# A change to a kernel

A Trainium2 kernel in raw Bass. Each change is traced through the code before it is run; then its result is given, and at the end why.

## The inputs

From the reference program:

~~~python
D_MODEL = 2048
BATCH = 1
SEQ = 256
DEPTH = 1
CHUNK = 64
N_META = 16
LEFT_PAD = CHUNK - N_META
Q_BLOCK = 128
MLA_HEADS = 16
Q_LORA = 512
KV_LORA = 512
QK_NOPE = 128
QK_ROPE = 64
V_HEAD = 128
MLA_WIDTH = MLA_HEADS * V_HEAD
MLA_SCALE = (QK_NOPE + QK_ROPE) ** -0.5
RET_HEADS = 8
RET_DK = 256
RET_DV = 256
RET_WIDTH = RET_HEADS * RET_DV
ROPE_BASE = 10000.0
IN_SIZES = (Q_LORA, KV_LORA, QK_ROPE, RET_HEADS * RET_DK, RET_HEADS * RET_DK, RET_WIDTH, RET_WIDTH, D_MODEL, D_MODEL)
IN_WIDTH = sum(IN_SIZES)
N_GROUPS = 4
EXPERTS_PER_GROUP = 8
N_EXPERTS = N_GROUPS * EXPERTS_PER_GROUP
TOP_K = 2
D_FF_EXPERT = 512
MOE_BLOCK = 128
ALPHA = (2.0 * DEPTH) ** 0.25
BETA = (8.0 * DEPTH) ** -0.25
LN_EPS = 1e-5
kernel_name = 'hybrid_mla_retention_hmoe_deepnorm'
_drawn_inputs = setup_inputs
def setup_inputs(seed: int = 0) -> dict:
    key = jax.random.key(seed)
    ks = jax.random.split(key, 24)
    f32 = jnp.float32
    def nrm(k, shape, scale):
        return jax.random.normal(k, shape, f32) * scale
    return {
        'x': nrm(ks[0], (BATCH, SEQ, D_MODEL), 1.0),
        'meta': nrm(ks[1], (N_META, D_MODEL), 1.0),
        'ln_in_g': 1.0 + nrm(ks[2], (D_MODEL,), 0.02),
        'ln_in_b': nrm(ks[3], (D_MODEL,), 0.02),
        'w_in': nrm(ks[4], (DEPTH, D_MODEL, IN_WIDTH), D_MODEL ** -0.5),
        'w_uq': nrm(ks[5], (DEPTH, Q_LORA, MLA_HEADS * (QK_NOPE + QK_ROPE)), Q_LORA ** -0.5),
        'w_ukv': nrm(ks[6], (DEPTH, KV_LORA, MLA_HEADS * (QK_NOPE + V_HEAD)), KV_LORA ** -0.5),
        'cq_g': 1.0 + nrm(ks[7], (DEPTH, Q_LORA), 0.02),
        'ckv_g': 1.0 + nrm(ks[8], (DEPTH, KV_LORA), 0.02),
        'ret_gn_g': 1.0 + nrm(ks[9], (DEPTH, RET_WIDTH), 0.02),
        'w_pa': nrm(ks[10], (DEPTH, MLA_WIDTH, D_MODEL), BETA * MLA_WIDTH ** -0.5),
        'w_pb': nrm(ks[11], (DEPTH, RET_WIDTH, D_MODEL), BETA * RET_WIDTH ** -0.5),
        'w_out': nrm(ks[12], (DEPTH, D_MODEL, D_MODEL), BETA * D_MODEL ** -0.5),
        'ln1_g': 1.0 + nrm(ks[13], (DEPTH, D_MODEL), 0.02),
        'ln1_b': nrm(ks[14], (DEPTH, D_MODEL), 0.02),
        'w_group': nrm(ks[15], (DEPTH, D_MODEL, N_GROUPS), D_MODEL ** -0.5),
        'b_group': nrm(ks[16], (DEPTH, N_GROUPS), 0.01),
        'w_expert': nrm(ks[17], (DEPTH, D_MODEL, N_EXPERTS), D_MODEL ** -0.5),
        'b_expert': nrm(ks[18], (DEPTH, N_EXPERTS), 0.01),
        'w1': nrm(ks[19], (DEPTH, N_EXPERTS, D_MODEL, D_FF_EXPERT), D_MODEL ** -0.5),
        'w3': nrm(ks[20], (DEPTH, N_EXPERTS, D_MODEL, D_FF_EXPERT), D_MODEL ** -0.5),
        'w2': nrm(ks[21], (DEPTH, N_EXPERTS, D_FF_EXPERT, D_MODEL), BETA * D_FF_EXPERT ** -0.5),
        'ln2_g': 1.0 + nrm(ks[22], (DEPTH, D_MODEL), 0.02),
        'ln2_b': nrm(ks[23], (DEPTH, D_MODEL), 0.02),
    }
def setup_inputs(seed=0):
    import zlib
    import numpy as np
    out = dict(_drawn_inputs(seed))
    spreads = {}
    factors = {'w_uq': 2.671,
     'cq_g': 8.0,
     'ckv_g': 8.0,
     'ret_gn_g': 32.166,
     'b_expert': 16.603,
     'ln2_g': 22.495,
     'ln2_b': 22.981,
     'b_group': 40.806}
    for name, (base, spread) in spreads.items():
        noise = np.random.default_rng([zlib.crc32(name.encode()), seed]).standard_normal(out[name].shape)
        drawn = base * np.exp(spread * noise) if base else spread * noise
        out[name] = __import__('jax').numpy.asarray(drawn.astype(out[name].dtype))
    for name, factor in factors.items():
        out[name] = (out[name] * factor).astype(out[name].dtype)
    return out
~~~

## The kernel

This version passes the check below. Parts that the changes do not touch are left out, as marked.

~~~python
from contextlib import ExitStack
import concourse.bass as bass
from concourse import mybir
F32 = mybir.dt.float32
F32R = mybir.dt.float32r
I32 = mybir.dt.int32
U32 = mybir.dt.uint32
ALU = mybir.AluOpType
ACT = mybir.ActivationFunctionType
AXX = mybir.AxisListType.X
P = 128
D_MODEL = 2048
KD = D_MODEL // P
N_META = 16
SEQ = 256
TT = SEQ // P
# ... lines 17 to 33 left out
N_EXP = N_GROUPS * PER_GROUP
FF = 512
KF = FF // P
SLOTS = 64
# ... lines 38 to 46 left out
N_KV = N_KR + 1
N_Q = N_KV + MLA_PAIRS
# ... lines 49 to 54 left out
def need(eng, sem, value):
    if not isinstance(value, int) or value > 0:
        eng.wait_ge(sem, value)
class Chain:
    def __init__(self, eng, sem):
        self.eng, self.sem, self.count, self.shift = eng, sem, 0, 0
    def after(self, ins):
        ins.then_inc(self.sem, 1)
        self.count += 1
        self.eng.wait_ge(self.sem, self.count + self.shift)
# ... lines 65 to 69 left out
def moe_trunk(nc, ins, out):
# ... lines 71 to 73 left out
    def place(name, shape, at, dtype=F32):
        size = 4
        for s in shape[1:]:
            size *= s
        assert base + at + size <= end, (name, base + at + size, end)
        return nc.alloc_sbuf_tensor_at(name, shape, dtype, offset=base + at)
    def sem(name):
        return ctx.enter_context(nc.semaphore(name))
    with ctx:
# ... lines 83 to 91 left out
        mrg = place("mrg", [P, TT, D_MODEL], 165888)
# ... lines 93 to 135 left out
        K0 = 204800
        ident = place("ident", [P, P], K0)
# ... lines 138 to 163 left out
        ps = ctx.enter_context(nc.psum_tensor("ps", [P, 8, 512], F32))
# ... lines 165 to 235 left out
        def rows(w, u, c0, width=512):
            return w[512 * u:512 * (u + 1), bass.ds(c0, width)].rearrange("(k p) n -> p k n", p=P)
# ... lines 238 to 246 left out
        PAIRS = N_EXP // 2
        SCRATCH_ROWS = 2 * SEQ
        OUTSIDE = 4 * SCRATCH_ROWS
        RING_AT = (32768, 49152, 0, 16384, 114688, 163840)
# ... lines 251 to 253 left out
        xs = place("xs", [P, TT, KD, P], 98304)
# ... lines 255 to 260 left out
        wr = place("wr", [P, KD, N_GROUPS + N_EXP], 199680)
        g1t = place("g1t", [P, KD], 201984)
        b1t = place("b1t", [P, KD], 202048)
        lgt = place("lgt", [N_GROUPS + N_EXP, SEQ], 199680)
        gwr = place("gwr", [P, KD, N_GROUPS + N_EXP], 202112)
        wsum = place("wsum", [P, 2, N_GROUPS + N_EXP], 204416)
        wsumb = place("wsumb", [P, 2, N_GROUPS + N_EXP], K0 + 3968)
        lraw = place("lraw", [P, TT, N_GROUPS + N_EXP], K0 + 4256)
        negmu = place("negmu", [P, TT], K0 + 4576)
# ... lines 270 to 276 stand in the diff
        ab = place("ab", [P, 2, FF], M0)
        sg = place("sg", [P, 4 * SLOTS], M0 + 4096)
        hv = place("hv", [P, KF, SLOTS], M0 + 5120)
        zeros = place("zeros", [P, 4 * SLOTS], 182272)
        pg = place("pg", [P, TT, 2 * SLOTS], M0 + 5120 + 1024)
# ... lines 282 to 299 left out
        before = place("before", [P, P], K0 + 3072)
        fold = place("fold", [P, SLOTS], K0 + 3584)
        order = place("order", [P, N_EXP], K0 + 3840)
        brt = place("brt", [P, N_GROUPS + N_EXP], K0 + 7616)
        nxf = place("nxf", [1, 4], K0 + 5664)
        nxi = place("nxi", [1, 4], K0 + 5696, I32)
# ... lines 306 to 313 stand in the diff
        s_h1 = sem("s_h1")
        s_ws = sem("s_ws")
        s_wsp = sem("s_wsp")
        s_wsc = sem("s_wsc")
        s_co = sem("s_co")
# ... lines 319 to 324 stand in the diff
        s_r1 = sem("s_r1")
        s_r2 = sem("s_r2")
        s_asg = sem("s_asg")
# ... lines 328 to 338 left out
        s_hm = sem("s_hm")
# ... lines 340 to 342 left out
        s_hp = sem("s_hp")
        s_hxh = sem("s_hxh")
        s_hxl = sem("s_hxl")
        s_pg = sem("s_pg")
        s_gt = sem("s_gt")
        s_xg = sem("s_xg")
        s_xgl = sem("s_xgl")
# ... lines 350 to 357 left out
        s_stc = sem("s_stc")
        s_own = sem("s_own")
# ... lines 360 to 372 left out
        w1, w3, w2 = ins["w1"][0], ins["w3"][0], ins["w2"][0]
# ... lines 374 to 389 left out
        def done(eng, turn, x):
            eng.wait_ge(s_used2, 24 * turn + x + 1)
        def body(first):
            return [*range(4), *range(4, 20)] if first else [*range(-4, 20)]
        def step(x, first):
            return x if first and x < 4 else x + 4
# ... lines 396 to 402 stand in the diff
        def sync_experts(sp):
            def load(turn, x, to, src):
                n = unit_no(turn, x)
                if n is None or n >= RING2:
                    done(sp, turn, x + LOAD2 - 1 - RING2)
                elif n < 4:
                    sp.wait_ge(s_ob, 2 * RET_PAIRS + 1)
                elif n < 8:
                    sp.wait_ge(s_wused, N_UNITS)
# ... lines 412 to 434 stand in the diff
                else:
                    down(turn, 12, 2 * p)
                    up(turn, 16, w3, 2 * p + 1)
            def one_round(turn, rounds):
                pair(turn, 0, first=True)
                with sp.Fori(1, PAIRS - 1) as p:
                    pair(turn + p, p)
                pair(turn + PAIRS - 1, PAIRS - 1, last=True)
                down(turn + PAIRS - 1, 20, N_EXP - 1)
                sp.wait_ge(s_all, rounds)
                for t in range(TT):
                    for r in range(2):
                        if isinstance(turn, int):
# ... lines 448 to 455 stand in the diff
            with sp.If(more > 0):
                with sp.Fori(0, more) as r:
                    sp.wait_ge(s_yy, TT * (r + 1))
                    one_round(PAIRS * (r + 1), r + 2)
            sp.dma_start(ln2g[:, :], ins["ln2_g"].broadcast_to([P, D_MODEL])).then_inc(s_ln2, 16)
            sp.dma_start(ln2b[:, :], ins["ln2_b"].broadcast_to([P, D_MODEL])).then_inc(s_ln2b, 16)
# ... lines 462 to 467 left out
        def stage_constants(pool):
# ... lines 469 to 481 left out
            nc.gpsimd.iota(tokm[:, :], [[P, TT]], -OUTSIDE, 1,
                           allow_small_or_imprecise_dtypes=True).then_inc(s_tok, 1)
        def pool_experts(pool):
            def scatter(filled, par):
                pool.wait_ge(s_h1, TT)
                pool.wait_ge(s_ye[par], filled)
# ... lines 488 to 498 stand in the diff
                if not isinstance(rounds, int):
                    pool.wait_ge(s_used2, 24 * PAIRS * rounds - 4)
                nc.gpsimd.tensor_tensor(marks[:, 5:6], half[:, 0:1], half[:, 0:1], ALU.mult).then_inc(s_all, 1)
            pairs(1, PAIRS)
# ... lines 503 to 509 left out
        def scalar_experts(act):
            def hi(turn, x):
# ... lines 512 to 514 left out
                if isinstance(turn, int) and 24 * turn + x <= HELD:
                    act.wait_ge(s_wused, N_UNITS)
                else:
# ... lines 518 to 524 stand in the diff
            def copy_up(turn, x, j, v):
                done(act, turn, x)
                need(act, s_hm, j)
                nc.scalar.activation(ab[:, v, :].rearrange("q (c p) -> q c p", c=KF),
                                     ps[:, v, :].rearrange("q (p c) -> q c p", c=KF),
                                     ACT.Copy).then_inc((s_ac, s_bc)[v], 1)
            def sigmoid(j):
                act.wait_ge(s_hm, j + 1)
                nc.scalar.activation(sg[:, :], ps[:, 6, 0:4 * SLOTS], ACT.Sigmoid).then_inc(s_sg, 1)
            def outputs(turn, x, j, par, before_):
# ... lines 535 to 537 left out
                nc.scalar.activation(yall[r, :].rearrange("p (b c) -> p b c", b=4), ps[r, 2:6, :],
                                     ACT.Copy, scale=wsc[r, par:par + 1]).then_inc(s_yc, 1)
            def last_outputs(turn):
                for c in range(2):
# ... lines 542 to 547 left out
                    nc.scalar.activation(yall[r, h].rearrange("p (b c) -> p b c", b=2), ps[r, b:b + 2, :],
                                         ACT.Copy, scale=wsc[r, 1:2]).then_inc((s_yh, s_yc)[c], 1)
            def pair(turn, par, first=False, early=None, last=False, rounds=None):
                for x in body(first):
# ... lines 552 to 572 left out
                    if k == (23 if last else 19):
                        outputs(turn, x, 2 * turn, 0, turn)
                    if k == 20 and last:
                        sigmoid(2 * turn + 1)
# ... lines 577 to 585 stand in the diff
            def one_round(turn, rounds, early=None):
                if not early:
                    for q in range(GQ):
# ... lines 589 to 593 left out
                with act.Fori(1, PAIRS // 2 - 1) as i:
# ... lines 595 to 605 left out
            for t in range(TT):
                act.wait_ge(s_h1, t + 1)
                nc.scalar.activation(xs[:, t, :, :], mrg[:, t, :].rearrange("q (p k) -> q k p", k=KD),
                                     ACT.Copy).then_inc(s_xs, 1)
# ... lines 610 to 625 left out
        def vector_experts(dve, own):
# ... lines 627 to 638 left out
            def stream(t):
                nc.vector.scalar_tensor_tensor(mrg[:, t, :], mrg[:, t, :], rstd[:, t:t + 1], ln1b[:, :], ALU.mult,
                                               ALU.add).then_inc(s_h1, 1)
            def gathered_rest(g, par, q, bank=None):
                dve.wait_ge(s_xg, GQ * g + q + 1)
                k = slice(4 * q, 4 * q + 4)
                nc.vector.tensor_tensor(xg[:, par, k, :, SLOTS:2 * SLOTS],
                                        ps[:, bank or 7 - q % 2, :].rearrange("p (k a s) -> p k a s", k=4, a=2),
                                        xg[:, par, k, :, 0:SLOTS].bitcast(F32), ALU.subtract).then_inc(s_xgl, 1)
# ... lines 648 to 684 left out
            own.after(nc.vector.scalar_tensor_tensor(r1[:, :, :], oh1[:, :, :], -4e30, r1[:, :, :], ALU.mult, ALU.add))
            first_max(r1[:, :, :], E, oh2[:, :, :], r2[:, :, :], rs[:, 8:10])
            routed.extend(range(begun + 1, own.count))
            nc.vector.tensor_tensor(asg[:, :, :], oh1[:, :, :], oh2[:, :, :], ALU.add).then_inc(s_asg, 1)
            dve.wait_ge(s_asg, 1)
            own.after(nc.vector.tensor_scalar(r1[:, :, :], asg[:, :, :], -1000.0, 1000.0, ALU.mult, ALU.add))
            dve.wait_ge(s_rank, 1)
            pr = ps[:, 6:8, 0:E]
# ... lines 693 to 704 stand in the diff
            nc.vector.tensor_reduce(rs[:, 18:19], r2[:, :, :].rearrange("p t e -> p (t e)"), AXX, ALU.max).then_inc(s_mxr, 1)
            lo(0, 2)
            for q in range(2, GQ):
# ... lines 708 to 719 left out
            def combine_weights():
# ... lines 721 to 732 left out
                own.after(nc.vector.tensor_tensor(rs[:, 16:18], ex[:, :, 0], ex[:, :, 1], ALU.add))
# ... lines 734 to 737 left out
                own.after(nc.vector.tensor_tensor(r2[:, :, :], oh2[:, :, :], ex[:, :, 1:2].broadcast_to([P, TT, E]), ALU.mult))
                own.after(nc.vector.tensor_tensor(wd[:, :, :, 0], wt[:, :, :], r2[:, :, :], ALU.add))
                dve.wait_ge(s_tok, 1)
# ... lines 741 to 747 stand in the diff
                ranks = rk_[:, :, bass.ds(2 * p, 2)].unsqueeze(3).broadcast_to([P, TT, 2, 2 * SLOTS])
                nc.vector.tensor_tensor(pd[:, :, :, :], slots, ranks, ALU.is_equal)
                nc.vector.tensor_copy(wdc[:, :, :, :], wd[:, :, bass.ds(2 * p, 2), :]).then_inc(s_pd, 1)
# ... lines 751 to 753 left out
            def product(j, par, before_):
# ... lines 755 to 763 left out
                nc.vector.tensor_tensor(hv[:, :, :], hv[:, :, :], b, ALU.mult).then_inc(s_hp, 1)
            def hidden_split(j, to=hx):
                dve.wait_ge(s_hp, j + 1)
# ... lines 767 to 770 left out
            def choices(t, rounds):
                for r in range(2):
                    dve.wait_ge(s_y[2 * t + r], 16 * rounds)
                nc.vector.tensor_tensor(acc[:, t, :], acc[:, t, :], yrow[:, t, 1, :], ALU.add).then_inc(s_yy, 1)
            def last_rest(turn, rounds):
                for c in range(2):
                    dve.wait_ge((s_yh, s_yc)[c], (rounds, 2 * turn + 2)[c])
# ... lines 778 to 782 left out
            def output_rest(j, par):
# ... lines 784 to 786 left out
                nc.vector.scalar_tensor_tensor(y, ps[r, 2:6, :], wsc[r, par:par + 1], y, ALU.mult,
                                               ALU.add).then_inc(s_ye[par], 1)
            def pair(turn, p, par, first=False, early=None, last=False):
                for x in body(first):
# ... lines 791 to 802 stand in the diff
                        early[k == 10]()
# ... lines 804 to 822 stand in the diff
                        lo(turn, x)
                pair(turn, 0, 0, first=True, early=early)
                if early:
                    dve.wait_ge(s_nx, 1)
                    more = dve.value_load(nxi[0:1, 0:1], min_val=0, max_val=ROUNDS - 1)
                with dve.Fori(0, PAIRS // 2 - 1) as i:
                    pair(turn + 1 + 2 * i, 1 + 2 * i, 1)
                    pair(turn + 2 + 2 * i, 2 + 2 * i, 0)
                pair(turn + PAIRS - 1, PAIRS - 1, 1, last=True)
# ... lines 832 to 836 left out
            with dve.If(more > 0):
                with dve.Fori(0, more) as r:
                    nc.vector.tensor_scalar_add(rk_[:, :, :], rk_[:, :, :], -float(SLOTS)).then_inc(s_next, 1)
# ... lines 840 to 847 left out
            def normal(t, c):
                h = slice(D_MODEL // 2 * c, D_MODEL // 2 * (c + 1))
                nc.vector.scalar_tensor_tensor(acc[:, t, h], acc[:, t, h], rstd[:, t:t + 1], ln2b[:, h], ALU.mult,
                                               ALU.add).then_inc(s_fin, 1)
# ... lines 852 to 855 left out
            nc.vector.scalar_tensor_tensor(acc[:, 0, 1536:], ps[:, FINAL_BANK[0][3], :], ALPHA, acc[:, 0, 1536:],
                                           ALU.mult, ALU.add).then_inc(s_acc, 1)
            dve.wait_ge(s_acc, 1)
            for c in range(4):
                collect(1, c)
                s = nc.vector.bn_stats(bst[:, 1, c, :], acc[:, 1, 512 * c:512 * (c + 1)])
                if c == 1:
                    dve.wait_ge(s_sum, 1)
                    nc.vector.tensor_scalar_mul(negmu[:, 0:1], mv[:, 0, 0:1], -1.0 / D_MODEL).then_inc(s_mean, 1)
# ... lines 865 to 869 left out
            nc.vector.tensor_scalar(var[:, 0:1], mv[:, 0, 1:2], 1.0 / D_MODEL, EPS, ALU.mult, ALU.add).then_inc(s_var, 1)
# ... lines 871 to 883 left out
        def tensor_experts(pe, turn_stream, logits):
# ... lines 885 to 893 left out
            for t in range(TT):
                m = nc.tensor.transpose(ps[:, 1, (N_GROUPS + N_EXP) * t:(N_GROUPS + N_EXP) * (t + 1)],
                                        lgt[:, P * t:P * (t + 1)], ident[0:N_GROUPS + N_EXP, 0:N_GROUPS + N_EXP])
# ... lines 897 to 900 left out
                keep_warm(1)
            pe.wait_ge(s_asg, 1)
            nc.tensor.matmul(ps[:, 6, 0:N_EXP], before[:, :], asg[:, 0, :], start=True, stop=True)
# ... lines 904 to 914 stand in the diff
                        m = nc.tensor.matmul(ps[:, bank, P * b:P * (b + 1)], xs[:, t, 4 * q + b, :], pg[:, t, :],
                                             start=t == 0, stop=t == 1, skip_group_check=True)
                m.then_inc(s_gt, 1)
            def unit(turn, x, pairs_, start, stop):
# ... lines 919 to 924 left out
                for i, (o, s, c) in enumerate(pairs_):
                    st, sp_ = (start and (i == 0 or not one)), (stop and (i == 3 or not one))
                    if raw:
                        m = nc.tensor.matmul(o, s.bitcast(F32), raw_of(turn, x)[:, c:c + 512], start=st, stop=sp_,
                                             skip_group_check=True)
                    else:
                        nc.tensor.matmul(o, s, wh2[:, x % HELD, c:c + 512], start=st, stop=False, skip_group_check=True)
                        m = nc.tensor.matmul(o, s, wl_of(turn, x)[:, c:c + 512], start=False, stop=sp_,
                                             skip_group_check=True)
                m.then_inc(s_used2, 1)
            def up(turn, x, u, v, par, a):
                o = ps[:, v, :]
# ... lines 937 to 943 stand in the diff
                for s, v in waits:
                    need(pe, s, v)
                for v in range(2):
                    for f in range(KF):
# ... lines 948 to 953 stand in the diff
                m.then_inc(s_hm, 1)
            def pair(turn, par, first=False, early=False, last=False, rounds=None):
                for x in body(first):
                    k = step(x, first)
                    j = 2 * turn
                    if early and k < 4:
                        pe.wait_ge(s_xgl, k + 1)
                    elif k == 0:
                        pe.wait_ge(s_xgl, GQ * turn + GQ)
                    if k == 0:
                        need(pe, s_ac, j)
                    if early and k == 8:
                        pe.wait_ge(s_mxr, 1)
                        nc.tensor.transpose(ps[0:1, 5, 0:P], rs[:, 18:19], ident[:, :]).then_inc(s_mxt, 1)
# ... lines 968 to 982 left out
                    if k < 4:
                        up(turn, x, u, 0, par, 0)
                    elif k < 8 or (20 <= k if last else 16 <= k < 20):
                        down(turn, x, u)
                    elif k < 12:
                        up(turn, x, u, 1, par, 0)
                    elif k < 16:
                        up(turn, x, u, 0, par, 1)
                    else:
# ... lines 992 to 1001 stand in the diff
                        pe.wait_ge(s_pd, turn + 1)
                        pe.wait_ge(s_hp, j)
                        for t in range(TT):
                            m = nc.tensor.transpose(ps[:, 7, P * t:P * (t + 1)],
                                                    pd[:, t, :, :].rearrange("p a s -> p (a s)")[:, SLOTS:3 * SLOTS],
                                                    ident[:, :])
# ... lines 1008 to 1014 stand in the diff
                                     start=True, stop=False, skip_group_check=True)
            def last_pair_back(t):
                for c in range(4):
                    nc.tensor.matmul(ps[:, FINAL_BANK[t][c], :], selt[:, P * t:P * (t + 1)], yall[:, 512 * c:512 * (c + 1)],
                                     start=False, stop=True, skip_group_check=True).then_inc(s_cmb, 1)
            def one_round(turn, rounds, early=False):
                if not early:
                    for q in range(GQ):
# ... lines 1023 to 1025 left out
                with pe.Fori(1, PAIRS // 2 - 1) as i:
                    pair(turn + 2 * i, 0)
                    pair(turn + 2 * i + 1, 1)
                pair(turn + PAIRS - 2, 0)
                pair(turn + PAIRS - 1, 1, last=True, rounds=rounds)
                last = turn + PAIRS - 1
                pe.wait_ge(s_hxl, 2 * last + 2)
                pe.wait_ge(s_hp, 2 * last + 2)
# ... lines 1034 to 1040 stand in the diff
                stream_back(1)
                last_pair_back(1)
            keep_warm(4, 0)
            pe.wait_ge(s_pg, 1)
            pe.wait_ge(s_xs, TT)
            for q in range(2):
                gather_blocks(q, FIRST_BANK[q])
# ... lines 1048 to 1060 left out
        def _(sp):
# ... lines 1062 to 1070 left out
            for c in range(2):
                sp.dma_start(unit_view(raw1, 0)[:, 2 * c:2 * c + 2, :],
                             rows(w_in, 0, C_CKV)[:, 2 * c:2 * c + 2, :]).then_inc((s_first, s_raw[0])[c], 16)
# ... lines 1074 to 1103 left out
            with sp.Fori(1, 4 + 1) as i:
# ... lines 1105 to 1107 left out
                sp.dma_start(yscr[bass.ds(P * i - P, P), :].rearrange("p (b c) -> p b c", c=4 * SLOTS),
                             zeros[:, :].unsqueeze(1).broadcast_to([P, KD // 2, 4 * SLOTS])).then_inc(s_zs, 16)
# ... lines 1110 to 1119 left out
        def _(act):
            def hi(n, turn=0):
# ... lines 1122 to 1125 left out
                nc.scalar.activation(wh[:, n % RING1, 0:c], raw1[:, n % RING1, 0:c], ACT.Copy).then_inc(s_wh, 1)
# ... lines 1127 to 1131 left out
            def latents(j, last):
                act.wait_ge(s_wused, last + 1)
# ... lines 1134 to 1141 left out
            def latent_hi(j, count):
                act.wait_ge(s_cn, KR * count)
                c = LAT_C0[j]
                nc.scalar.activation((cqh, ckh)[j][:, :, c:LT], csq[:, j, :, c:LT], ACT.Copy).then_inc(s_ch, 1)
            def key_copy(g):
                act.wait_ge(s_wused, N_KV + g + 1)
                b = 4 * (g % 2)
                nc.scalar.activation(kn[:, 2 * g:2 * g + 2, :], ps[:, b:b + 2, 0:LT], ACT.Copy).then_inc(s_kc, 1)
            def query_copy(g):
                act.wait_ge(s_wused, N_Q + g + 1)
                b = 2 * (g % 4)
                nc.scalar.activation(qro[:, 2 * g + 1, :], ps[:, b + 1, 0:SEQ], ACT.Copy).then_inc(s_qc, 1)
                nc.scalar.activation(qn[:, 2 * g:2 * g + 2, :], ps[:, b, :].rearrange("p (a q) -> p a q", a=2),
                                     ACT.Copy).then_inc(s_qc, 1)
# ... lines 1156 to 1163 left out
            def transposed(h):
# ... lines 1165 to 1167 left out
                nc.scalar.activation(ptm[0:2 * N_META, h % 2, :], ps[0:2 * N_META, 6 + h % 2, SEQ:2 * SEQ],
                                     ACT.Copy).then_inc(s_ptc, 1)
            def sigmoid_a(c):
                act.wait_ge(s_wused, N_GA + 4 * (c + 1))
                b = 2 * (c % 2)
                nc.scalar.activation(mrg[:, :, 512 * c:512 * (c + 1)], ps[:, b:b + 2, :], ACT.Sigmoid).then_inc(s_g, 1)
# ... lines 1174 to 1180 left out
            nc.scalar.activation(grow[:, :], ps[0:2 * KD, 7, 0:P], ACT.Copy).then_inc(s_gc0, 1)
            for c in range(2):
# ... lines 1183 to 1185 left out
                nc.scalar.activation(wh[:, 0, U // 2 * c:U // 2 * (c + 1)], raw1[:, 0, U // 2 * c:U // 2 * (c + 1)],
                                     ACT.Copy).then_inc((s_wh0, s_wh)[c], 1)
# ... lines 1188 to 1196 left out
            for n in range(N_GA):
# ... lines 1198 to 1203 left out
                if n == N_KV:
                    act.wait_ge(s_wused, N_KR + 1)
                    nc.scalar.activation(krt[:, :], ps[:, 4, 0:LT], ACT.Copy).then_inc(s_krc, 1)
# ... lines 1207 to 1233 left out
            def values(g, x):
                act.wait_ge(s_task, 10 * g + x + 1)
                if x < 2:
                    nc.scalar.activation(vn[:, x, :], ps[:, 6 + x, :], ACT.Copy).then_inc(s_vn, 1)
                else:
                    nc.scalar.activation(vnm[0:N_META, :], ps[0:N_META, 6, :], ACT.Copy).then_inc(s_vn, 1)
# ... lines 1240 to 1242 left out
            def retention(turn, first=False):
                for k in range(16):
                    hi(N_RET + k + 2, 4 * turn)
                    if k == 12:
                        act.wait_ge(s_wused, N_RET + 12 + 16 * turn)
                        act.wait_ge(s_rqr, turn + 1)
                        nc.scalar.activation(vt[:, :, :], ps[:, 2:6, 0:LT], ACT.Copy).then_inc(s_vt, 1)
# ... lines 1250 to 1269 left out
            for b in range(KD):
                act.wait_ge(s_mt, b + 1)
                nc.scalar.activation(oth[:, b, :], ps[:, b % 8, 0:SEQ], ACT.Copy).then_inc(s_mth, 1)
            def turned(j):
                act.wait_ge(s_yt, j + 1)
                act.wait_ge(s_rd, 4)
                nc.scalar.activation(yt[:, 4 * j:4 * j + 4, :],
                                     ps[:, 2 * j:2 * j + 2, :].rearrange("p b (k q) -> p (b k) q", k=2),
                                     ACT.Copy).then_inc(s_ytc, 1)
# ... lines 1279 to 1283 left out
            nc.scalar.activation(lgt[:, :], ps[0:N_GROUPS + N_EXP, 0, 0:SEQ], ACT.Copy).then_inc(s_lgc, 1)
            scalar_experts(act)
        @block.vector
        def _(dve):
# ... lines 1288 to 1332 left out
            def mean_square(j, count):
                dve.wait_ge(s_ss, count)
                c = LAT_C0[j]
                nc.vector.tensor_scalar(crs[:, j, c:LT], ps[:, SS_BANK[j], c:LT], 1.0 / RANK, EPS, ALU.mult,
                                        ALU.add).then_inc(s_sv, 1)
# ... lines 1338 to 1369 left out
            def rotary_queries(g):
# ... lines 1371 to 1375 left out
                nc.vector.tensor_tensor(dst, dst, raw, ALU.add).then_inc(s_qr, 1)
# ... lines 1377 to 1455 left out
            def merge_b(turn):
# ... lines 1457 to 1459 left out
                nc.vector.tensor_tensor(dst, dst, gtmp[:, :, :], ALU.add).then_inc(s_m, 1)
# ... lines 1461 to 1468 left out
            def rope(dst, banks, width, c0, done):
# ... lines 1470 to 1478 left out
                nc.vector.tensor_tensor(dst[:, :, 1, :], dst[:, :, 1, :], tb, ALU.add).then_inc(done, 1)
# ... lines 1480 to 1643 left out
        def _(pe):
# ... lines 1645 to 1709 left out
            for u in range(4):
                t_unit(N_CKV + u, 0, u, [(4 + b, 0, True) for b in range(4)], ready=4 * u,
                       turned=4 * u + 4 if u < 3 else None)
# ... lines 1713 to 1738 left out
            def values(g):
                n, bank = N_KV + g, 4 * (g % 2) + 2
# ... lines 1741 to 1744 left out
                for col, c, opens in ((0, X0, True), (2 * VH, X1, False)):
                    for k in range(4):
                        for j, (s, w) in enumerate(((ckh, w4[0]), (ckh, w4[1]), (ckl, w4[0]))):
                            nc.tensor.matmul(ps[:, bank, col:col + 2 * VH], s[:, k, c:c + P],
                                             w[:, k, :, NOPE:NOPE + VH],
                                             start=opens and k == 0 and j == 0, stop=k == 3 and j == 2,
                                             skip_group_check=True)
# ... lines 1752 to 1759 left out
            def queries(g):
                n, bank = N_Q + g, 2 * (g % 4)
# ... lines 1762 to 1768 left out
                for b, col, opens, part in ((0, 0, True, 0), (0, SEQ, False, 2), (1, 0, True, 1)):
                    for k in range(4):
                        c = 384 * k + P * part
                        for j, (w, s) in enumerate(((wh, cqh), (wh, cql), (wl, cqh))):
                            m = nc.tensor.matmul(ps[:, bank + b, col:col + SEQ], w[:, n % RING1, c:c + P], s[:, k, X0:LT],
                                                 start=opens and k == 0 and j == 0, stop=k == 3 and j == 2,
                                                 skip_group_check=True)
# ... lines 1776 to 1803 left out
            def weigh(h):
# ... lines 1805 to 1810 left out
                nc.tensor.matmul(o[:, P:SEQ], vx[:, 1, v], pt[:, h % 2, SEQ:3 * P], start=False, stop=True,
                                 skip_group_check=True).then_inc(s_pv, 1)
# ... lines 1813 to 1869 left out
            def ret_values(g, x):
                r, c0, bank = ((P, X0, 6), (P, X1, 7), (N_META, 0, 6))[x]
# ... lines 1872 to 1898 left out
            def retain(g, a):
                pe.wait_ge(s_std, 3 * g + 3)
                v = slice(DK * a, DK * (a + 1))
                for t in range(TT):
                    o = ps[:, 6 + a, DK * t:DK * (t + 1)]
                    nc.tensor.matmul(o, stm[:, a, P * t:P * (t + 1)], vnm[:, v], start=True, stop=False,
                                     skip_group_check=True)
                    m = nc.tensor.matmul(o, st[:, a, P * t:P * (t + 1)], vn[:, 0, v], start=False, stop=t == 0,
                                         skip_group_check=True)
                m = nc.tensor.matmul(o, st[:, a, 2 * P:3 * P], vn[:, 1, v], start=False, stop=True,
                                     skip_group_check=True)
# ... lines 1910 to 1976 left out
            for j in range(4):
                bank = 2 * j
# ... lines 1979 to 2057 left out
~~~

## The check

Each version is built for the chip and then run in the instruction-level simulator with its race detector on. The run must end, and the outputs must be finite and agree with the reference within bounds. A version can fail by a data race, a semaphore race, a deadlock, NaN or inf, wrong values, a read of memory that it has not written, or a refusal by the build. The simulator fills memory that was never written with NaN and refuses most reads of bytes that still belong to an earlier tile. The race detector takes semaphore waits and drains, with what follows from them, as order. Queue order serves between TensorE's matmuls and transposes, except in the row-tile case below; on another engine it does not order a compute instruction's write after an earlier compute instruction's read, whatever the distance. It also counts as data races, when nothing orders them, two engines on one PSUM bank and 32-partition quadrant, reads included; two matmuls from different row tiles of one tiling mode into one bank and quadrant; and two Pool instructions in which different Q7 cores both read or both write the same 16 partitions, the cores being counted from each operand's start partition. A wait on an engine's compute instruction covers its earlier compute instructions. Most reads of SBUF or PSUM bytes last written under another tensor's name are refused, padding included.

## Change 1, to the kernel above

~~~diff
--- before.py
+++ after.py
@@ -270,7 +270,8 @@
         yrow = place("yrow", [P, TT, 2, D_MODEL], RING_AT[0])
         acc = yrow[:, :, 0, :]
         selt = place("selt", [P, SEQ], 182272)
-        xn = place("xn", [P, TT, D_MODEL], 131072)
+        xn = place("xn", [P, TT, D_MODEL], RING_AT[3])
+        xrows = place("xrows", [P, KD, P], 98304)
         ln2g = place("ln2g", [P, D_MODEL], RING_AT[2])
         ln2b = place("ln2b", [P, D_MODEL], RING_AT[2] + 8192)
         M0 = 183296
@@ -306,8 +307,11 @@
         tokm = place("tokm", [P, TT], K0 + 5152)
         beyond = place("beyond", [P, 1], K0 + 5184)
         dest = place("dest", [P, 2], K0 + 5216, U32)
+        rowno = place("rowno", [P, 1], K0 + 5280, U32)
         wsc = place("wsc", [P, 2], K0 + 5248)
         gscr = nc.dram_tensor("gscr", (2, D_MODEL), F32).ap()
+        xscr = nc.dram_tensor("xscr", (SEQ, D_MODEL), F32).ap()
+        xnat = nc.dram_tensor("xnat", (SEQ, D_MODEL), F32).ap()
         yscr = nc.dram_tensor("yscr", (SCRATCH_ROWS, D_MODEL), F32).ap()
         s_c2 = sem("s_c2")
         s_tok = sem("s_tok")
@@ -319,6 +323,12 @@
         s_yt = sem("s_yt")
         s_ytc = sem("s_ytc")
         s_xs = sem("s_xs")
+        s_xst = sem("s_xst")
+        s_nat = sem("s_nat")
+        s_no = sem("s_no")
+        s_noc = sem("s_noc")
+        s_rows = sem("s_rows")
+        s_turned = sem("s_turned")
         s_lgt = sem("s_lgt")
         s_lgc = sem("s_lgc")
         s_lg = sem("s_lg")
@@ -396,7 +406,7 @@
         GQ = 4
         G_AT = (4, 8, 16, 20)
         FIRST_BANK = (7, 6, 5, 4)
-        G_FIRST = (8, 10, 16, 20)
+        G_FIRST = (16, 17, 19, 21)
         LAST_BANK = (0, 1, 6, 7)
         FINAL_BANK = ((2, 3, 4, 5), LAST_BANK)
         routed = []
@@ -412,23 +422,33 @@
                 elif n < 10:
                     sp.wait_ge(s_lgt, 1)
                 else:
-                    sp.wait_ge(s_xs, TT)
+                    sp.wait_ge(s_nat, 16 * TT)
                 sp.dma_start(to, src).then_inc(s_raw2[x % RING2 // LOAD2], 16)
-            def up(turn, x, w, e):
+            def up(turn, x, w, e, part=(0, 2)):
                 v = w[bass.ds(e, 1), :, :].rearrange("a (p k) n -> p (a k) n", p=P)
-                for u in (0, 2):
+                for u in part:
                     to = raw2[(x + u) % RING2 // 2]
                     load(turn, x + u, to[:, :, :].rearrange("p s (k n) -> p (s k) n", k=4), v[:, 4 * u:4 * u + 8, :])
             def down(turn, x, e):
                 v = w2[bass.ds(e, 1), :, :].rearrange("a (p c) n -> p (a c) n", p=P)
                 for c in (0, 2):
                     load(turn, x + c, raw2[(x + c) % RING2 // 2][:, :, :], v[:, c:c + 2, :])
+            def store_stream():
+                for t in range(TT):
+                    sp.wait_ge(s_xs, t + 1)
+                    sp.dma_start(xscr[P * t:P * (t + 1), :], xs[:, t, :, :].rearrange("q k p -> q (k p)")).then_inc(s_xst, 16)
+                    sp.dma_start(xnat[P * t:P * (t + 1), :], mrg[:, t, :]).then_inc(s_nat, 16)
             def pair(turn, p, first=False, last=False):
                 up(turn, 0 if first else -4, w1, 2 * p)
                 if not first:
                     down(turn, 0, 2 * p - 1)
                 up(turn, 4, w3, 2 * p)
-                up(turn, 8, w1, 2 * p + 1)
+                if first and isinstance(turn, int):
+                    up(turn, 8, w1, 2 * p + 1, (0,))
+                    store_stream()
+                    up(turn, 8, w1, 2 * p + 1, (2,))
+                else:
+                    up(turn, 8, w1, 2 * p + 1)
                 if last:
                     up(turn, 12, w3, 2 * p + 1)
                     down(turn, 16, 2 * p)
@@ -448,8 +468,10 @@
                             done(sp, turn + PAIRS - 1, 12 + 2 * t + r)
                         sp.dma_start(yrow[:, t, r, :],
                                      yscr[SEQ * r + P * t:SEQ * r + P * (t + 1), :]).then_inc(s_y[2 * t + r], 16)
-                if isinstance(turn, int):
-                    done(sp, turn + PAIRS - 1, 17)
+                for t in range(TT):
+                    if isinstance(turn, int):
+                        done(sp, turn + PAIRS - 1, 18 + t)
+                    sp.dma_start(xn[:, t, :], xnat[P * t:P * (t + 1), :]).then_inc(s_own, 16)
             one_round(0, 1)
             sp.wait_ge(s_nx, 1)
             more = sp.value_load(nxi[0:1, 0:1], min_val=0, max_val=ROUNDS - 1)
@@ -488,11 +510,23 @@
                 pool.indirect_dma_start(yscr[:, :], bass.IndirectOffsetOnAxis(dest[0:SLOTS, par:par + 1], 0),
                                         yall[own_rows(par), :], None, bounds_check=SCRATCH_ROWS - 1,
                                         oob_is_err=False).then_inc(s_scat[par], 16)
+            def rows(n, turned=None):
+                pool.wait_ge(s_xst, 16 * TT)
+                if isinstance(n, int):
+                    pool.wait_ge(s_noc, n)
+                    pool.wait_ge(s_gt, GQ)
+                else:
+                    pool.wait_ge(s_turned, turned)
+                pool.indirect_dma_start(xrows[:, :, :].rearrange("q k p -> q (k p)"), None, xscr[:, :],
+                                        bass.IndirectOffsetOnAxis(rowno[:, 0:1], 0), bounds_check=SEQ - 1,
+                                        oob_is_err=False).then_inc(s_rows, 16)
             def pairs(first, end):
                 with pool.Fori(first, end) as p:
                     scatter(p, 0)
+                    rows(p + 1, p)
                     scatter(p, 1)
             pool.wait_ge(s_zs, 16 * (SCRATCH_ROWS // P))
+            rows(1)
             def rows_there(rounds):
                 for par in range(2):
                     pool.wait_ge(s_scat[par], 16 * PAIRS * rounds - 16)
@@ -518,7 +552,12 @@
                     done(act, turn, x - HELD)
                 nc.scalar.activation(wh2[:, x % HELD, :], raw_of(turn, x), ACT.Copy).then_inc(s_wh2, 1)
             def gathered(g, par, q, bank=None):
-                act.wait_ge(s_gt, GQ * g + q + 1)
+                if isinstance(g, int) and g == 0:
+                    act.wait_ge(s_gt, q + 1)
+                elif q == GQ - 1:
+                    act.wait_ge(s_turned, g)
+                else:
+                    act.wait_ge(s_gt, (GQ - 1) * g + q + 2)
                 nc.scalar.activation(xg[:, par, 4 * q:4 * q + 4, :, 0:SLOTS],
                                      ps[:, bank or 7 - q % 2, :].rearrange("p (k a s) -> p k a s", k=4, a=2),
                                      ACT.Copy).then_inc(s_xg, 1)
@@ -577,9 +616,6 @@
                     if k == 10 and last:
                         act.wait_ge(s_st, rounds)
                         nc.scalar.activation(selt[:, :], ps[:, 7, 0:SEQ], ACT.Copy, scale=1.0 / ALPHA).then_inc(s_stc, 1)
-                    if k in (1, 10) and last:
-                        nc.scalar.activation(xn[:, k % 2, :].rearrange("q (p k) -> q k p", k=KD),
-                                             xs[:, k % 2, :, :], ACT.Copy).then_inc(s_own, 1)
                     for q in range(GQ):
                         if k == (G_FIRST if first else G_AT)[q] and not last:
                             gathered(turn + 1, 1 - par, q)
@@ -693,12 +729,20 @@
             own.after(nc.vector.tensor_tensor(rk_[:, :, 0:E], pr, r1[:, :, :], ALU.add))
             own.after(nc.vector.tensor_scalar_add(rk_[:, :, E:E + 2], rk_[:, :, 0:2], -float(SLOTS)))
             def gather_matrix(g, col):
-                need(dve, s_gt, GQ * g)
+                if isinstance(g, int) and g == 1:
+                    dve.wait_ge(s_gt, GQ)
+                need(dve, s_no, g - 1)
                 slots = slots2[:, :].rearrange("p (a s) -> p a s", a=2).unsqueeze(1).broadcast_to([P, TT, 2, SLOTS])
                 ranks = rk_[:, :, bass.ds(col, 2)].unsqueeze(3).broadcast_to([P, TT, 2, SLOTS])
                 nc.vector.tensor_tensor(pg[:, :, :].rearrange("p t (a s) -> p t a s", a=2), slots, ranks,
                                         ALU.is_equal).then_inc(s_pg, 1)
+            def row_numbers(n, bank, mixed=0):
+                dve.wait_ge(s_no, n)
+                need(dve, s_hm, mixed)
+                need(dve, s_rows, 16 * (n - 1))
+                nc.vector.tensor_tensor(rowno[:, 0:1], ps[:, bank, 2:3], beyond[:, :], ALU.add).then_inc(s_noc, 1)
             gather_matrix(0, 0)
+            own.after(nc.vector.memset(beyond[:, :], float(OUTSIDE)))
             own.after(nc.vector.scalar_tensor_tensor(r2[:, :, :], rk_[:, :, 0:E], 1.0, asg[:, :, :], ALU.add, ALU.mult))
             for q in range(2):
                 gathered_rest(0, 0, q, FIRST_BANK[q])
@@ -741,7 +785,6 @@
                 own.after(nc.vector.scalar_tensor_tensor(wd[:, :, :, 1], oh2[:, :, :], float(SEQ),
                                                          tokm[:, :].unsqueeze(2).broadcast_to([P, TT, E]),
                                                          ALU.mult, ALU.add))
-                own.after(nc.vector.memset(beyond[:, :], float(OUTSIDE)))
             def select(turn, p):
                 need(dve, s_hm, 2 * turn)
                 slots = slots2[:, :].unsqueeze(1).unsqueeze(1).broadcast_to([P, TT, 2, 2 * SLOTS])
@@ -791,12 +834,16 @@
                     k = step(x, first)
                     if k == (11 if first else 5):
                         select(turn, p)
-                    if k == 2 and first:
+                    if k == 1 and first:
                         gather_matrix(turn + 1, 2 * p + 2)
+                    if k == 8 and first:
+                        row_numbers(turn + 1, 3)
+                        gather_matrix(turn + 2, 2 * p + 4)
                     if k == 20 and last:
                         product(2 * turn + 1, 1, turn)
                         hidden_split(2 * turn + 1, hx2)
                     if k == 13 and early:
+                        row_numbers(turn + 2, 7, 2 * turn + 1)
                         hidden(2 * turn, 0, turn)
                     lo(turn, x + HELD)
                     if k in (3, 10) and early:
@@ -804,19 +851,20 @@
                     if k == 0 and not first:
                         hidden(2 * turn - 1, 1, turn - 1)
                     if k == 1 and not first and not last:
-                        gather_matrix(turn + 1, 2 * p + 2)
+                        gather_matrix(turn + 2, 2 * p + 4)
                     for q in range(GQ):
                         if k == (G_FIRST if first else G_AT)[q] and not last:
                             gathered_rest(turn + 1, 1 - par, q)
                     if k == 7 and not first:
                         output_rest(2 * turn - 1, 1)
                     if k == 12 and not early:
+                        if not last:
+                            row_numbers(turn + 2, 7, 2 * turn + 1)
                         hidden(2 * turn, 0, turn)
                     if k == (23 if last else 19):
                         output_rest(2 * turn, 0)
             def one_round(turn, rounds, early=None):
                 if not early:
-                    gather_matrix(turn, 0)
                     for q in range(GQ):
                         gathered_rest(turn, 0, q)
                     for x in range(HELD):
@@ -904,11 +952,19 @@
             nc.tensor.matmul(ps[:, 7, 0:N_EXP], ones[:, :], asg[:, 0, :], start=True, stop=False)
             nc.tensor.matmul(ps[:, 7, 0:N_EXP], before[:, :], asg[:, 1, :], start=False, stop=True).then_inc(s_rank, 1)
             def gather(g, q, *waits):
-                pe.wait_ge(s_pg, g + 1)
+                pe.wait_ge(s_rows, 16 * g)
                 for s, v in waits:
                     need(pe, s, v)
                 need(pe, s_xgl, GQ * g + max(q - 1, 0))
-                gather_blocks(q, 7 - q % 2)
+                for b in range(4):
+                    m = nc.tensor.transpose(ps[:, 7 - q % 2, P * b:P * (b + 1)], xrows[:, 4 * q + b, :], ident[:, :])
+                m.then_inc(s_turned if q == GQ - 1 else s_gt, 1)
+            def number_rows(n, bank):
+                pe.wait_ge(s_pg, n + 1)
+                for t in range(TT):
+                    m = nc.tensor.matmul(ps[:, bank, 2:3], pg[:, t, :], tokm[:, t:t + 1], start=t == 0, stop=t == 1,
+                                         skip_group_check=True)
+                m.then_inc(s_no, 1)
             def gather_blocks(q, bank):
                 for b in range(4):
                     for t in range(TT):
@@ -937,7 +993,7 @@
                 unit(turn, x, [(o, xg[:, par, 4 * u + k, a, :], 512 * k) for k in range(4)], u == 0, u == 3)
             def down(turn, x, c, banks=(2, 3, 4, 5), of=hx):
                 unit(turn, x, [(ps[:, banks[nb], :], of[:, c, :], 512 * nb) for nb in range(4)], c == 0, c == 3)
-            def mix(turn, j, a, *waits):
+            def mix(turn, j, a, *waits, number=False):
                 pe.wait_ge(s_ac, j + 1)
                 pe.wait_ge(s_bc, j + 1)
                 pe.wait_ge(s_pd, turn + 1)
@@ -948,6 +1004,8 @@
                         c = SLOTS * (4 * v + f)
                         nc.tensor.matmul(ps[:, 6, c:c + SLOTS], ab[:, v, P * f:P * (f + 1)], fold[:, :],
                                          start=True, stop=True, skip_group_check=True)
+                if number:
+                    number_rows(turn + 2, 7)
                 for t in range(TT):
                     m = nc.tensor.matmul(ps[:, 7, 0:2], pd[:, t, a, :], wdc[:, t, a, :], start=t == 0, stop=t == 1,
                                          skip_group_check=True)
@@ -992,10 +1050,14 @@
                         up(turn, x, u, 1, par, 1)
                     if early and k < 2:
                         gather_blocks(2 + k, FIRST_BANK[2 + k])
+                    if first and k == 3:
+                        pe.wait_ge(s_tok, 1)
+                        number_rows(turn + 1, 3)
                     if k == 0 and not first:
                         mix(turn - 1, j - 1, 1)
                     if k == (14 if early else 12):
-                        mix(turn, j, 0, *([(s_hp, j), (s_stc, rounds)] if last else [(s_xgl, GQ * (turn + 1) + 2)]))
+                        mix(turn, j, 0, *([(s_hp, j), (s_stc, rounds)] if last else
+                                          [(s_xgl, GQ * (turn + 1) + (0 if first else 2))]), number=not last)
                     if k == 20 and last:
                         mix(turn, j + 1, 1, (s_hp, j + 1))
                     if k == 8 and last:
@@ -1008,7 +1070,7 @@
                         m.then_inc(s_st, 1)
                     for q in range(GQ):
                         if k == (G_FIRST if first else G_AT)[q] and not last:
-                            gather(turn + 1, q, (s_hp, j if q < 2 else j + 1))
+                            gather(turn + 1, q, (s_hp, j if q < 2 and not first else j + 1))
             def stream_back(t):
                 for c in range(4):
                     nc.tensor.matmul(ps[:, FINAL_BANK[t][c], :], ident[:, :], xn[:, t, 512 * c:512 * (c + 1)],
@@ -1034,7 +1096,7 @@
                 for c in range(KF):
                     down(last, 20 + c, c, LAST_BANK, hx2)
                 pe.wait_ge(s_ye[0], last + 1)
-                pe.wait_ge(s_own, 2 * rounds)
+                pe.wait_ge(s_own, 16 * TT * rounds)
                 stream_back(0)
                 pe.wait_ge(s_ye[1], last + 1)
                 last_pair_back(0)
~~~

### Trace

1. The diff, in order:
- `xn` moves from 131072 to `RING_AT[3]` = 16384. New `xrows` [128,16,128] sits at 98304, the address of `xs`.
- New `rowno` (U32), DRAM `xscr` and `xnat`, and semaphores `s_xst`, `s_nat`, `s_no`, `s_noc`, `s_rows`, `s_turned`.
- `G_FIRST` becomes (16, 17, 19, 21).
- SP: ring units from 10 on wait `s_nat`. `store_stream` writes xs and mrg to DRAM. `xn` is loaded from `xnat`.
- Pool: `rows` gathers token rows into `xrows`.
- ACT: new counts in `gathered`; the copies into `xn` go.
- DVE: `gather_matrix` runs a pair earlier, `row_numbers` is added, the `beyond` memset moves up.
- PE: `gather` becomes transposes; `number_rows` uses bank 3 or 7, column 2; `mix` and `s_own` waits change.

2. Ring slot reuse. mrg spans 165888 to 182272 and ring slot 5 spans 163840 to 180224. Does a load overwrite mrg before it is stored? In the first pair SP loads units 0, 2, 4, 6, 8, then runs `store_stream`, then loads unit 10 after `sp.wait_ge(s_nat, 16 * TT)` = 32. Both stores share `s_nat`, but only the full 32 is used. `s_xs` follows `s_h1`, so mrg and xs are complete before each store. Closed by that wait.

3. `xn` at 16384 to 32768 is ring slot 3. With twelve units in the ring, units 18 and 19 of the last pair use it. `done(sp, turn + PAIRS - 1, 18 + t)` waits `s_used2` at 379, then 380, before each 8192-byte half is loaded. The removed wait for unit 17, which protected the ln2 loads, is covered by these. PE waits `s_own` at 16*2*rounds = 32, matching two DMAs. `xnat` has natural feature order, as the old unpermuting copy produced.

4. Counts of `s_gt` and `s_turned`. Group 0 posts four increments on `s_gt`; every later group posts three, plus one on `s_turned`. Group 1, q=0 is count 5, and `(GQ - 1) * g + q + 2` = 5. Group 15, q=2 gives 49, against 4+14*3+3 = 49. The last quarter of group g waits `s_turned` at g. The counts agree.

5. Row-number production. Group 1: DVE makes pg at k=1 after `s_gt` 4, PE forms the numbers in bank 3 at k=3 after `s_pg` 2, DVE reads at k=8 after `s_no` 1. It then makes pg for group 2, whose WAR is closed by `need(dve, s_no, 1)`. In turn t the mix forms number t+2; in turn 14 that is 16, with pg column 32, which exists as `rk_[:, :, E:E + 2]`. The last pair forms none, and a next round begins at 17. The sequence has no gap.

6. Does the mix's `start=True` on bank 7 columns 0:2 destroy column 2? The Trainium skill's PSUM page says such a matmul clears written bits, not data. Column 2 has finished accumulating, so it survives. DVE reads it only after `s_hm` = 2*turn+1, so PE is off the bank. Later bank 7 gathers at k=16 or above wait `s_hp` j+1, issued after `row_numbers` on DVE. In the first pair q=0 and q=1 also use j+1. No bank conflict follows.

7. Pool loop: `rows(p + 1, p)` waits `s_xst` and `s_turned`, with no `s_noc`. Can it read an old rowno? In the first round the transpose that posts `s_turned` p is in turn p-1 and waited `s_hp` 2(p-1)+1. That product follows `row_numbers(p + 1)` on DVE at k=12, or at k=13 in the early pair. In the first round the wait covers it. DVE's next rowno write waits `s_rows` 16*(n-1). PE waits `s_rows` 16*g, and only one gather is in flight. The order is closed for the first round.

8. Possible cycles. rows(1) needs both stores (after unit 8 is loaded), the group 0 matmuls, and number 1; none needs group 1. rows(2) follows `scatter(1, 0)`, which needs `s_ye[0]` 1 from turn 0, and PE wants it in turn 1 at k=4. At p=15, rows(16) needs `s_turned` 15 from turn 14. No cycle appears in the printed lines.

9. Layout. `xs` is stored as row token, columns (k p). A gathered row therefore holds x[token, p*16+k] at (k,p), and its transpose has features on partitions and slots on columns, exactly the shape that `gather_blocks` gave. The DVE add reads one PSUM and one SBUF input and writes U32, as `dest` is typed; that is legal for the engine.

10. Who writes every byte of `xrows`? `tokm` starts at -2048. A filled slot gives token-2048, and adding `beyond` (2048) gives the token. An empty slot has an all-zero pg column, so its number is 2048. `bounds_check=SEQ - 1` is 255 with `oob_is_err=False`, so that slot's row is not transferred. 256 tokens times two choices over 32 experts average 16 assignments for 64 slots, so most of the 128 partitions are skipped.

11. Is `xrows` initialised anywhere first? No memset of it is in the diff, and the name is new, so no omitted passing line can write it. Its bytes at 98304 to 106496 were last written by ACT as `xs`. PE then runs `nc.tensor.transpose(..., xrows[:, 4 * q + b, :], ident[:, :])` over all 128 partitions. For group 1, skipped partitions still hold `xs` bytes. Numerically they are finite and the later selection gives empty slots no weight, so NaN is not the issue. The stated ownership rule is: the read is of bytes last written under another tensor's name. The Trainium skill does not say whether a skipped row counts as written; by the bytes moved it does not.

12. Placement of `rowno` at K0+5280: wsc ends at K0+5256 and nxf begins at K0+5664. Omitted placements between them cannot be checked.

13. Ranking. Counters, WAR edges and banks close in the first round. The open fault is the first transpose of `xrows` with skipped rows, met on every schedule at turn 0, k=16. The forecast is a refused stale read; the residual chance is that the simulator credits the gather with its whole destination.

Verdict before the run: it reads memory that it has not written, or goes out of bounds (chance of passing: 46 in 100).

### Result

The version passed the check.

## Why change 1 passed

A near version failed with a data race:

~~~text
PsumBankConflict: PSUM bank conflict (core 0): DVE READ(ps) and the earlier PE WRITE(ps) both use PSUM bank 7, partitions 0-31, and nothing orders them: the earlier instruction is PE instruction #6478 and engine DVE is only synchronized with PE instructions through #6476.
Prior Instruction I-11529 :  PE Matmult out=[dt.float32@ps_set+3584:[[4096, 128], [1, 2]]] in=[dt.float32@wdc_164_set+4:[[8, 128], [1, 2]], dt.float32@pd_163_set+256:[[512, 128], [1, 128]]] start_tensor_calc=False stop_tensor_calc=True tile_size=(128, 128) tile_position=(0, 0)  update:S[s_hm]++1
[cut]
~~~

From that version to this one:

~~~diff
--- before.py
+++ after.py
@@ -737,6 +737,7 @@
                 nc.vector.tensor_tensor(pg[:, :, :].rearrange("p t (a s) -> p t a s", a=2), slots, ranks,
                                         ALU.is_equal).then_inc(s_pg, 1)
-            def row_numbers(n, bank):
+            def row_numbers(n, bank, mixed=0):
                 dve.wait_ge(s_no, n)
+                need(dve, s_hm, mixed)
                 need(dve, s_rows, 16 * (n - 1))
                 nc.vector.tensor_tensor(rowno[:, 0:1], ps[:, bank, 2:3], beyond[:, :], ALU.add).then_inc(s_noc, 1)
@@ -843,5 +844,5 @@
                         hidden_split(2 * turn + 1, hx2)
                     if k == 13 and early:
-                        row_numbers(turn + 2, 7)
+                        row_numbers(turn + 2, 7, 2 * turn + 1)
                         hidden(2 * turn, 0, turn)
                     lo(turn, x + HELD)
@@ -859,5 +860,5 @@
                     if k == 12 and not early:
                         if not last:
-                            row_numbers(turn + 2, 7)
+                            row_numbers(turn + 2, 7, 2 * turn + 1)
                         hidden(2 * turn, 0, turn)
                     if k == (23 if last else 19):
~~~

The tightest place is the DVE read of `ps[:, bank, 2:3]` in bank 7. In `mix`, `number_rows(turn + 2, 7)` posts `s_no`. PE then issues two more matmuls into `ps[:, 7, 0:2]`, and the last posts `s_hm`. So `dve.wait_ge(s_no, n)` alone lets DVE read while PE still writes that bank. `need(dve, s_hm, mixed)` with `2 * turn + 1` is the count that this mix posts, so it covers both matmuls.

The near version lacked that wait. Its message names the write at `ps_set+3584`, which is bank 7 column 0 (7*512), with operands `pd_163_set+256` and `wdc_164_set+4` (t = 1, a = 0), updating `s_hm`. DVE was synchronized only through #6476, two before #6478. #6476 is likely the matmul that posts `s_no`. Different columns do not help: the check's rule and the Trainium skill's PSUM page both go by bank and quadrant.

The data in column 2 survives because its sum is complete and the mix's `start` clears written bits, not data. The bank 3 read needs no such count: PE's next writes there are the down products at k = 16. They follow a mix that waited for `s_pd`, which `select` posts at k = 11, after the DVE read at k = 8.

`xrows` overwrites `xs` only after `pool.wait_ge(s_xst, 16 * TT)` and `pool.wait_ge(s_gt, GQ)`, so the stores and the group 0 matmuls have finished reading.

On a chip. No chip run of this version is shown, and a pass in the simulator leaves that open.

The trace in hindsight. Step 11 went wrong. From "by the bytes moved it does not" it inferred that the read breaks the ownership rule. The arithmetic in step 10 holds: an empty slot gives 2048, above `SEQ - 1`. The run shows that reading `xrows[:, 4 * q + b, :]` afterwards is not refused. Most likely the checker credits the gather with its whole destination, but the pass does not prove the mechanism.

The code supports the numerical half: skipped partitions hold finite `xs` rows or earlier gathered rows, a transpose keeps each in its own slot column, and `pd` has no match for an empty slot. Step 13 was right that the transpose with skipped rows is met on every schedule, but it should have left the refusal as an open point instead of making it the forecast.

Step 6 found the real risk and its closing wait. It omitted the q = 0 gather into bank 7 at k = 4 of later pairs, whose wait `s_hp` j also follows `row_numbers` on DVE.

To carry over. When a small result is added to a PSUM bank that PE writes again straight afterwards, check that the reader waits for the last matmul into that bank and quadrant, not only for the one that made its column. A skipped gather row whose written status no rule settles remains an open point, with the old bytes' finiteness and later weight checked separately.
